# A change to a kernel

A Trainium2 kernel in Tile. Each change is traced through the code before it is run; then its result is given, and at the end why.

## The inputs

From the reference program:

~~~python
D_MODEL = 1024
BATCH = 1
SEQ = 1024
DEPTH = 2
MEM_TOKENS = 256
N_MIXERS = 2
MIX_WIDTH = 2 * D_MODEL
XATTN_WIDTH = MIX_WIDTH // 4
TOKEN_WIDTH = MIX_WIDTH - XATTN_WIDTH
XATTN_HEADS = 4
XATTN_HEAD_DIM = XATTN_WIDTH // XATTN_HEADS
S5_GROUP = 16
S5_STATE = 64
S5_GROUPS = TOKEN_WIDTH // S5_GROUP
GDN_HEAD_DIM = 128
GDN_V_HEADS = TOKEN_WIDTH // GDN_HEAD_DIM
GDN_QK_HEADS = GDN_V_HEADS // 2
GDN_QK_WIDTH = GDN_QK_HEADS * GDN_HEAD_DIM
CONV_WIDTH = 4
CHUNK = 64
NORM_EPS = 1e-6
S5_IN = 2 * TOKEN_WIDTH + 2 * XATTN_WIDTH
GDN_IN = 2 * GDN_QK_WIDTH + TOKEN_WIDTH + 2 * GDN_V_HEADS + TOKEN_WIDTH + 2 * XATTN_WIDTH
kernel_name = "hybrid_s5_gdn_xattn_trunk"
_first_inputs = setup_inputs
_narrow_inputs = setup_inputs
~~~

## The kernel

This version passes the check below. Parts that the changes do not touch are left out, as marked.

~~~python
import math
from contextlib import ExitStack
from functools import partial
from itertools import cycle
import concourse.bass as bass
import concourse.tile as tile
from concourse import mybir
from concourse._compat import with_exitstack
from concourse.masks import make_identity
F32 = mybir.dt.float32
F32R = mybir.dt.float32r
I32 = mybir.dt.int32
AF = mybir.ActivationFunctionType
ALU = mybir.AluOpType
MUL, ADD, SUB = ALU.mult, ALU.add, ALU.subtract
AX = mybir.AxisListType.X
PSUM = bass.MemoryType.PSUM
# ... lines 18 to 20 left out
L = 1024
KD = 8
TAU = 8
NG = 96
def drain(steps):
    while True:
        try:
            next(steps)
        except StopIteration as e:
            return e.value
class Ordered:
    def __init__(self, tc, eng):
        self.tc, self.eng, self.on = tc, eng, False
    def pin(self, ins):
        return self.tc.keep_in_program_order(ins) if self.on else ins
    def matmul(self, *a, **kw):
        return self.pin(self.eng.matmul(*a, **kw))
    def transpose(self, *a, **kw):
        return self.pin(self.eng.transpose(*a, **kw))
class Kern:
    def __init__(self, tc, A, out):
        self.tc, self.nc, self.A, self.out = tc, tc.nc, A, out
        self.v, self.act, self.pe, self.pool = self.nc.vector, self.nc.scalar, Ordered(tc, self.nc.tensor), self.nc.gpsimd
        self.n = 0
    def tl(self, pool, shape, name, dt=F32, bufs=None):
        kw = {"bufs": bufs} if bufs else {}
        return pool.tile(list(shape), dt, name=name, tag=name, **kw)
    def once(self, pool, shape, name, dt=F32):
        self.n += 1
        return pool.tile(list(shape), dt, name=f"{name}_{self.n}", bufs=1)
    def dma(self, out, in_):
        self.nc.sync.dma_start(out=out, in_=in_)
    def tt(self, out, a, b, op, eng=None):
        (eng or self.v).tensor_tensor(out=out, in0=a, in1=b, op=op)
# ... lines 55 to 59 left out
    def stt(self, out, a, s, b, op0, op1):
        self.v.scalar_tensor_tensor(out=out, in0=a, scalar=s, in1=b, op0=op0, op1=op1)
    def split(self, src, hi, lo, eng=None):
# ... lines 63 to 77 left out
        for _ in range(3):
# ... lines 79 to 86 left out
        mm(ps, lhsT=wh, rhs=rh, start=start, stop=False)
        mm(ps, lhsT=wh, rhs=rl, start=False, stop=False)
        mm(ps, lhsT=wl, rhs=rh, start=False, stop=stop)
    def weight(self, src, cols=128, nk=8):
        ring = next(self.rings)
        raw = ring.tile([128, nk, cols], F32, name="wraw", tag="wraw")
        hi = ring.tile([128, nk, cols], F32R, name="whi", tag="whi")
        lo = ring.tile([128, nk, cols], F32R, name="wlo", tag="wlo")
        with self.tc.high_priority(offset=self.ahead):
# ... lines 96 to 98 left out
    def project(self, pieces, rhs, n=512, m=128):
        return drain(self.project_by_k(pieces, rhs, n, m))
    def project_by_k(self, pieces, rhs, n=512, m=128):
        at = (lambda c, k, s: rhs[k][c][:, s]) if isinstance(rhs, list) else (lambda c, k, s: rhs[c][:, k, s])
        toks = rhs[0][0].shape[1] if isinstance(rhs, list) else rhs[0].shape[2]
        nh = toks // n
        ps = [self.pp.tile([128, n], F32, name="pp", tag="pp") for _ in range(nh)]
        K = sum(p.shape[1] for p in pieces)
        k = 0
        for p in pieces:
            hi, lo = self.weight(p, cols=p.shape[2], nk=p.shape[1])
            for j in range(p.shape[1]):
                yield
                for h in range(nh):
                    s = slice(h * n, h * n + n)
                    self.mm3(ps[h][0:m], (hi[:, j], lo[:, j]), (at(0, k, s), at(1, k, s)),
                             k == 0, k == K - 1)
                k += 1
        return ps
    def constants(self, cp):
# ... lines 119 to 127 left out
        self.late = []
        for nm, shape in (("mnw", (128, 2, 8)), ("nw", (128, 2, 8)), ("fnw", (128, 8)),
                          ("s5_d", (16, 96)), ("b_glu", (128, 12)), ("conv_w", (128, 24, 4)),
                          ("gnw", (128, 1))):
            t = self.once(cp, shape, nm)
            if nm not in ("mnw", "nw"):
                self.late.append((t, nm))
            setattr(self, nm, t)
    def square_sum(self, wp, acc, x, first, bufs=2, eng=None):
# ... lines 137 to 145 left out
    def rstd_cols(self, wp, acc, nch, name):
        nt = acc.shape[1] // 128
        ss = self.pa.tile([128, 512], F32, name="ps_a", tag="ps_a")
# ... lines 149 to 154 left out
    def on_partitions(self, wp, cols, name):
        out = []
        nt = cols.shape[1]
        for t0 in range(0, nt, 4):
            n = min(4, nt - t0)
            rb = self.pa.tile([128, 512], F32, name="ps_a", tag="ps_a")
# ... lines 161 to 164 left out
            out.append(rb[:, 0:128 * n])
        return out
    def rows_to(self, dst, halves):
        o = 0
        for r in halves:
            self.act.copy(dst[:, o:o + r.shape[1]], r)
            o += r.shape[1]
    def weighted(self, x, w, hi, lo):
        self.act.activation(hi, x, AF.Copy, scale=w)
        self.stt(lo, x, w, hi.bitcast(F32), MUL, SUB)
    def memory_inputs(self, wp):
        mt = self.memT = self.once(wp, (128, 8, 256), "memT")
        with self.tc.high_priority(offset=5000):
            self.dma(self.mnw, self.A["mnw"])
            self.act.copy(self.once(wp, (128, 1), "table"), self.ones[:, 0:1])
            for k in range(0, 8, 2):
                self.dma(mt[:, k:k + 2], self.A["memT"][k:k + 2].rearrange("k p t -> p k t"))
    def memory_norm(self, wp):
        acc = self.once(wp, (128, 256), "macc")
# ... lines 184 to 190 left out
        self.mrow = self.once(wp, (128, 256), "mrow")
        self.rows_to(self.mrow, self.on_partitions(wp, mcol, "mn"))
    def memory(self, layer, wp):
        mt = self.memT
        hh, hl = self.tl(wp, (128, 8, 256), "mh", F32R), self.tl(wp, (128, 8, 256), "ml", F32R)
        for k in range(8):
            self.weighted(mt[:, k], self.mnw[:, layer, k:k + 1], hh[:, k], hl[:, k])
        if layer == 0:
            self.memory_norm(wp)
        for ct in range(8):
            ps, = self.project([self.A["w_kv"][layer, ct]], (hh, hl), n=256)
            t = self.tl(wp, (128, 256), "kvt", bufs=2)
            self.tt(t, ps, self.mrow, MUL)
            if ct >= 4:
                pt = self.pa.tile([128, 512], F32, name="ps_a", tag="ps_a")
                for b in range(2):
                    self.pe.transpose(pt[:, 128 * b:128 * b + 128], t[:, 128 * b:128 * b + 128], self.ident)
                t = self.tl(wp, (128, 256), "kvu", bufs=2)
                self.act.copy(t, pt[:, 0:256])
            self.dma(self.kvd[layer][ct], t)
    def scaled(self, out, ps, rb, fn=None):
        n = ps[0].shape[1]
        for i, p in enumerate(ps):
            s = slice(n * i, n * i + n)
            with self.tc.high_priority(offset=self.ahead):
                self.tt(out[:, s], p, rb[:, s], MUL)
        if fn is not None:
# ... lines 218 to 227 stand in the diff
        kv = []
        for o in (0, 4):
            raw = self.tl(ap, (128, 256), f"kvr{o}")
            self.dma(raw, self.kvd[layer][o + h])
            kv.append([self.tl(ap, (128, 256), f"kv{o}{i}", F32R) for i in "hl"])
            self.split(raw, *kv[-1])
        (kh, kl), (vh, vl) = kv
        q, sg = self.tl(ap, (128, 512), "q"), self.tl(ap, (128, 512), "sg")
        self.dma(q, self.qx[h][:, hs])
        self.dma(sg, self.gx[h][:, hs])
        qh, ql = self.tl(ap, (128, 512), "qh", F32R), self.tl(ap, (128, 512), "ql", F32R)
        self.split(q, qh, ql)
        pr = self.tl(ap, (128, 4, 256), "pr")
        mx, sm = self.tl(ap, (128, 4), "mx"), self.tl(ap, (128, 4), "sm")
        for t2 in range(2):
            sc = self.pa.tile([128, 2, 256], F32, name="ps_a", tag="ps_a")
            for j in range(2):
                t = 2 * t2 + j
                s = slice(128 * t, 128 * t + 128)
# ... lines 247 to 249 left out
            self.ts(m, m, -scale, MUL)
            for j in range(2):
                t = 2 * t2 + j
                self.act.activation(pr[:, t], sc[:, j], AF.Exp, bias=mx[:, t:t + 1], scale=scale,
# ... lines 254 to 257 left out
        yield
        ph, pl = self.tl(ap, (128, 2, 512), "ph", F32R), self.tl(ap, (128, 2, 512), "pl", F32R)
        for b in range(2):
            pt = self.pa.tile([128, 512], F32, name="ps_a", tag="ps_a")
            for t in range(4):
                self.pe.transpose(pt[:, 128 * t:128 * t + 128], pr[:, t, 128 * b:128 * b + 128], self.ident)
            self.act.copy(ph[:, b], pt)
            self.tt(pl[:, b], pt, ph[:, b].bitcast(F32), SUB)
        po = self.pa.tile([128, 512], F32, name="ps_a", tag="ps_a")
        for b in range(2):
            d = slice(128 * b, 128 * b + 128)
# ... lines 269 to 271 left out
        self.dma(dst[:, hs], yx)
        yield
    def s5_parameters(self, pool, tmp):
        nc, v, tt, ts, stt, A = self.nc, self.v, self.tt, self.ts, self.stt, self.A
        f = math.factorial
        def T(shape=(128, NG), dt=F32):
            return self.once(tmp, shape, "s5t", dt)
        def P(name, shape=(128, NG)):
            t = self.once(pool, shape, "s5" + name)
            setattr(self, "s5" + name, t)
            return t
        lr, li, ls = T(), T(), T()
        self.dma(lr, A["lam_re"])
        self.dma(li, A["lam_im"])
        self.dma(ls, A["log_step"].broadcast_to([128, NG]))
        sgn, nsgn = P("sgn", (128, 1)), P("nsgn", (128, 1))
# ... lines 288 to 290 left out
        def exp(x):
            xc, m, r, p, e = T(), T(), T(), T(), T(dt=I32)
# ... lines 293 to 295 left out
            ts(m, m, MAGIC, SUB)
            stt(r, m, -0.693359375, xc, MUL, ADD)
            stt(r, m, 2.12194440e-4, r, MUL, ADD)
            ts(p, r, 1.0 / 5040, MUL)
            for k in (720, 120, 24, 6, 2, 1):
                stt(p, p, 1.0 / k, r, ADD, MUL)
# ... lines 302 to 305 left out
            stt(p, x, lo, p, ALU.is_ge, MUL)
            return p
        dt = exp(ls)
        x, th, k, r = T(), T(), T(), T()
# ... lines 310 to 313 left out
        ts(k, k, MAGIC, SUB)
# ... lines 315 to 401 left out
        for nm, src in (("fh", fh), ("fe", e)):
            dst = P(nm, (128, 12, 4))
# ... lines 404 to 411 left out
    def s5_groups(self, wp, steps):
        def T(name, shape, bufs=None):
            return self.tl(wp, shape, name, F32, bufs)
        def load(ct):
            U[ct] = T("U", (128, 8, 128))
            self.dma(U[ct].rearrange("p g k -> p (g k)"), self.ud[ct].rearrange("t (h g) k -> (t h) (g k)", g=8))
# ... lines 418 to 446 left out
        slot = {0: [(scan, 1, 0)], 2: [(maps, 2, 0)], 5: [(out, 0), (load, 2), (inputs, 3)], 6: [(powers, 3, 0)],
                8: [(scan, 1, 1), (rotate, 2)], 11: [(maps, 2, 1), (response, 2)], 12: [(powers, 3, 1)]}
        for ct in range(-3, 12):
# ... lines 450 to 454 left out
        drain(steps)
    def s5_powers(self, ct, hf, wp, bc):
        tt = self.tt
        def T(name, shape, bufs=None):
# ... lines 459 to 465 left out
        def mt(t, k):
# ... lines 467 to 478 left out
        p1 = self.pa.tile([128, 4, 128], F32, name="ps_a", tag="ps_a")
# ... lines 480 to 483 left out
        p2 = self.pa.tile([128, 128], F32, name="ps_a", tag="ps_a")
# ... lines 485 to 490 left out
    def s5_rotations(self, ct, wp):
        act, tt = self.act, self.tt
        ke, E = self.tl(wp, (128, 4, 128), "ke", F32, 1), self.tl(wp, (128, 2, 4, 128), "E", F32, 1)
# ... lines 494 to 497 left out
        act.activation(rn, kf, AF.Copy, bias=MAGIC)
        self.stt(kf, rn, MAGIC, kf, SUB, SUB)
        tt(kf, kf, ke, SUB)
        act.activation(rn, kf, AF.Copy, bias=MAGIC)
# ... lines 502 to 504 left out
        act.activation(kf, kf, AF.Sin, scale=SC)
        act.activation(rn, rn, AF.Sin, bias=self.s5hp, scale=-SC)
        both = []
        for hf in range(2):
# ... lines 509 to 513 left out
    def s5_scan(self, ct, hf, wp, U, R, wb):
        v, act, pe, tt = self.v, self.act, self.pe, self.tt
        ga = 8 * ct + 4 * hf
        er, ei = R[:, 0], R[:, 1]
        def T(name, shape, bufs=None):
# ... lines 519 to 524 left out
        pv = self.pa.tile([128, 4, 128], F32, name="ps_a", tag="ps_a")
# ... lines 526 to 545 left out
        py = self.pa.tile([128, 4, 128], F32, name="ps_a", tag="ps_a")
# ... lines 547 to 554 left out
    def layer1(self):
        tc, A = self.tc, self.A
        P = partial(tc.tile_pool, reuse_waits="tile")
        with P(name="h1", bufs=1) as hp:
            h = self.hidden(hp)
            with P(name="s5p", bufs=1, side="right") as sp:
                with P(name="s5tmp", bufs=1, side="right") as tmp, P(name="mem", bufs=1, side="right") as mp:
# ... lines 562 to 564 left out
                    with P(name="ld1", bufs=1, side="right") as wp:
# ... lines 566 to 584 left out
                        for i in range(2):
                            drain(self.s5_input(i, h, wp))
# ... lines 587 to 591 left out
                        for i in range(2, 4):
                            drain(self.s5_input(i, h, wp))
                with P(name="s5w", bufs=2, side="right") as wp:
                    tiles = iter([partial(self.s5_input, i, h) for i in range(4, 12)] +
                                 [partial(self.s5_gate, i, h) for i in range(12)] +
                                 [partial(self.attention_input, i, h) for i in range(8)])
                    def steps():
                        for one in range(25):
                            yield from next(tiles)(wp)
# ... lines 601 to 616 left out
            with P(name="pj", bufs=2, side="right") as pw:
                todo = list(tiles)
                for i, one in enumerate(todo):
                    drain(one(pw))
# ... lines 621 to 626 left out
        for ct in range(12):
# ... lines 628 to 650 left out
        with P(name="yo", bufs=1, side="right") as yp, P(name="x1", bufs=1, side="right") as xp:
# ... lines 652 to 654 left out
            for half in range(2):
# ... lines 656 to 661 left out
                for ct in range(KD):
# ... lines 663 to 671 left out
                    self.stt(lo, per(x), w, hi.bitcast(F32), MUL, SUB)
# ... lines 673 to 684 left out
    def s5_input(self, i, h, wp):
        ps = yield from self.project_by_k([self.A["s5_w_in"][i]], h)
        t = self.tl(wp, (128, L), "pj")
        self.scaled(t, ps, h[2])
        self.dma(self.ud[i].rearrange("t c k -> c t k"), t.rearrange("c (t k) -> c t k", t=TAU))
    def s5_gate(self, i, h, wp):
        ps = yield from self.project_by_k([self.A["s5_w_in"][12 + i]], h)
        t = self.tl(wp, (128, L), "pj")
        self.scaled(t, ps, h[2], AF.Silu)
        self.dma(self.gate[i], t)
    def attention_input(self, i, h, wp):
        ps = yield from self.project_by_k([self.A["s5_w_in"][24 + i // 2 + 4 * (i % 2)]], h)
        t = self.tl(wp, (128, L), "pj")
        self.scaled(t, ps, h[2], AF.Silu if i % 2 else None)
        self.dma((self.gx if i % 2 else self.qx)[i // 2], t)
    def gdn_scalars(self, sp, wp, h):
        v, act, pe, tt, ts, stt, A = self.v, self.act, self.pe, self.tt, self.ts, self.stt, self.A
        def P(name):
            t = self.once(sp, (128, 8, 12), "g" + name)
            setattr(self, "g" + name, t)
            return t
        def T():
            return self.once(wp, (128, 8, 12), "gt")
        w2 = self.w_ab
        ps = [self.pp.tile([128, 512], F32, name="pp", tag="pp") for _ in range(2)]
        for k in range(KD):
            for i, p in enumerate(ps):
                s = slice(512 * i, 512 * i + 512)
# ... lines 713 to 717 left out
        ab, cross = self.once(wp, (24, L), "ab"), self.once(wp, (24, L), "ab")
        for i, p in enumerate(ps):
            s = slice(512 * i, 512 * i + 512)
            act.copy(cross[:, s], p[32:56])
            tt(ab[:, s], p[0:24], cross[:, s], ADD)
        tt(ab, ab, h[2][0:24], MUL)
        pt = self.pa.tile([128, 512], F32, name="ps_a", tag="ps_a")
        for c in range(8):
            pe.transpose(pt[:, 24 * c:24 * c + 24], ab[:, 128 * c:128 * c + 128], self.ident[0:24, 0:24])
        src = pt[:, 0:192].rearrange("p (c h) -> p c h", c=8)
        al, db = self.once(wp, (128, 12), "al"), self.once(wp, (128, 12), "db")
        self.dma(al, A["a_log"].broadcast_to([128, 12]))
        self.dma(db, A["dt_bias"].broadcast_to([128, 12]))
        def bc(t):
            return t.unsqueeze(1).broadcast_to([128, 8, 12])
        x, e, u, l, g = T(), T(), T(), T(), T()
        tt(x, src[:, :, 0:12], bc(db), ADD)
        act.activation(e, x, AF.Abs)
        act.activation(e, e, AF.Exp, scale=-1.0)
        act.activation(al, al, AF.Exp)
        ts(u, e, 1.0, ADD)
        act.activation(l, u, AF.Ln)
        stt(g, u, -1.0, e, ADD, SUB)
        v.reciprocal(out=u, in_=u)
        tt(g, g, u, MUL)
        tt(l, l, g, SUB)
        stt(x, x, 0.0, l, ALU.max, ADD)
        stt(g, x, -1.0, bc(al), MUL, MUL)
        be = P("be")
        act.activation(be, src[:, :, 12:24], AF.Sigmoid)
        tri, sel = self.once(wp, (128, 128), "tri"), self.once(wp, (128, 128), "sel")
        self.pool.affine_select(out=tri, in_=self.ones, pattern=[[1, 128]], compare_op=ALU.is_ge, fill=0.0,
                                base=0, channel_multiplier=-1)
        self.pool.affine_select(out=sel, in_=self.ones, pattern=[[0, 128]], compare_op=ALU.is_ge, fill=0.0,
                                base=-127, channel_multiplier=1)
        pg = self.pa.tile([128, 512], F32, name="ps_a", tag="ps_a")
        flat = lambda t: t.rearrange("p c h -> p (c h)")
        pe.matmul(pg[:, 0:96], lhsT=tri, rhs=flat(g), start=True, stop=True)
        G, eG, dl, eL = P("G"), P("eG"), P("dl"), P("eL")
        act.copy(flat(G), pg[:, 0:96])
        pl = self.pa.tile([128, 512], F32, name="ps_a", tag="ps_a")
        pe.matmul(pl[:, 0:96], lhsT=sel, rhs=flat(G), start=True, stop=True)
        act.activation(flat(eL), pl[:, 0:96], AF.Exp)
# ... lines 761 to 766 stand in the diff
        self.pe.transpose(pr[0:96, 0:128], t.rearrange("p c h -> p (c h)"), self.ident)
        sb = self.once(wp, (96, 128), "rows")
# ... lines 769 to 776 stand in the diff
        for j in range(1, 4):
            self.stt(o, x[:, j:j + L], self.conv_w[:, ct, j:j + 1], o, MUL, ADD)
        self.act.activation(o, o, AF.Silu)
        self.dma(self.qkv[ct], o)
        return o
    def token_major(self, wp, ct, o):
        for c4 in range(2):
            pt = self.pa.tile([128, 4, 128], F32, name="ps_a", tag="ps_a")
            for j in range(4):
                c = 4 * c4 + j
                self.pe.transpose(pt[:, j], o[:, 128 * c:128 * c + 128], self.ident)
            if ct >= 6:
                kt = self.tl(wp, (128, 4, 128), "ktt")
                self.act.copy(kt, pt)
# ... lines 791 to 795 left out
    def gdn_norms(self, sp, wp):
        tt, ts, act = self.tt, self.ts, self.act
        var = self.once(wp, (128, 8, 12), "nv")
        ts(var, self.ssq, EPS, ADD)
        y = self.rsqrt(wp, var, (128, 8, 12), "qk")
        self.rq, self.rk = self.once(sp, (128, 8, 6), "rq"), self.once(sp, (128, 8, 6), "rk")
        ts(self.rq, y[:, :, 0:6], 128 ** -0.5, MUL)
        ts(self.rk, y[:, :, 6:12], 1.0, MUL)
        rk2 = self.rk.unsqueeze(3).broadcast_to([128, 8, 6, 2])
        v4 = lambda t: t.rearrange("p c (h e) -> p c h e", e=2)
        br = self.once(wp, (128, 8, 12), "br")
        tt(v4(br), v4(self.gbe), rk2, MUL)
        self.rows(wp, br, self.Brow)
        self.nbr, self.dlr = self.once(sp, (128, 8, 12), "nbr"), self.once(sp, (128, 8, 12), "dlr")
        self.stt(self.nbr, br, -1.0, self.geG, MUL, MUL)
        tt(v4(self.dlr), v4(self.gdl), rk2, MUL)
    def g_tiles(self, gp):
        once, v = self.once, self.v
        self.negm = once(gp, (128, 128), "negm")
# ... lines 815 to 822 stand in the diff
        cs = slice(128 * c, 128 * c + 128)
        kq = self.tl(gp, (128, 3, 2, 128), "kq")
# ... lines 825 to 850 stand in the diff
        self.dma(self.ATd[c, hf], AT)
# ... lines 852 to 858 stand in the diff
                pe.transpose(pt[:, h], MT[:, h0 + h], self.ident)
            h1 = slice(h0, h0 + n)
# ... lines 861 to 886 stand in the diff
            s = slice(32 * b, 32 * b + 32)
            self.dma(N[s, :, s], self.Dn[c // 2][c % 2, b, h6].rearrange("h j i -> j h i"))
        for b in range(2):
# ... lines 890 to 895 stand in the diff
                pe.matmul(y[a:a + 32, h], lhsT=Lm[b:b + 32, h, a:a + 32], rhs=N[b:b + 32, h, b:b + 32],
                          start=True, stop=True, tile_position=(b, a))
# ... lines 898 to 903 stand in the diff
                      tile_position=(0, 0))
            pe.matmul(z[32:64, h], lhsT=Y1[0:32, h], rhs=T64[0:32, h, 0:32], start=True, stop=True,
                      tile_position=(0, 32))
            pe.matmul(z[64:96, h], lhsT=T22[64:96, h], rhs=Y1[64:96, h], start=True, stop=True,
                      tile_position=(64, 64))
# ... lines 909 to 928 stand in the diff
        cs = slice(128 * c, 128 * c + 128)
        sh = (128, 6, 128)
        h6 = slice(6 * hf, 6 * hf + 6)
        S = self.S
        def two(n=(4, 2)):
            return [self.pa.tile([128, 4, 128], F32, name="ps_a", tag="ps_a") for _ in n]
        def parts(ps):
            return ((slice(0, 4), ps[0]), (slice(4, 6), ps[1][:, 0:2]))
        def col(t):
            return t[:, c, h6].unsqueeze(2).broadcast_to([128, 6, 128])
        first, last = c == 0, c == 7
        kq = None if first else self.load_kq(c, hf, gp)
        AT, N, vT = (self.tl(gp, sh, nm) for nm in ("AT", "N", "vT"))
        self.dma(N, self.Nd[c, hf])
        self.dma(AT, self.ATd[c, hf])
# ... lines 944 to 947 left out
        def state(i):
            ps = two()
            for j in range(3):
                h = 6 * hf + 2 * j
                pe.matmul(ps[j // 2][:, 2 * (j % 2):2 * (j % 2) + 2], lhsT=kq[:, j, i], rhs=S[:, h:h + 2],
                          start=True, stop=True)
            return ps
        r = self.tl(gp, sh, "r")
        ps = two()
# ... lines 957 to 960 left out
        if not first:
            ps = state(0)
            for h in range(6):
                stt(r[:, h], ps[h // 4][:, h % 4], self.nbr[:, c, 6 * hf + h:6 * hf + h + 1], r[:, h], MUL, ADD)
        ps = two()
        for h in range(6):
            pe.matmul(ps[h // 4][:, h % 4], lhsT=N[:, h], rhs=r[:, h], start=True, stop=True)
        vn = self.tl(gp, sh, "vn")
        vd = None if last else self.tl(gp, sh, "vd")
        for s, p in parts(ps):
            if not last:
                tt(vd[:, s], p, col(self.dlr)[:, s], MUL)
            act.copy(vn[:, s], p)
        o = self.tl(gp, sh, "o", bufs=3)
        if not first:
            ps = state(1)
            for h in range(6):
                act.activation(o[:, h], ps[h // 4][:, h % 4], AF.Copy,
                               scale=self.geG[:, c, 6 * hf + h:6 * hf + h + 1])
        if not last:
# ... lines 981 to 984 left out
            if first:
                for s, p in parts(ps):
                    act.copy(S[:, h6][:, s], p)
            for h in range(0 if first else 6):
                q = 6 * hf + h
                stt(S[:, q], S[:, q], self.geL[:, c, q:q + 1], ps[h // 4][:, h % 4], MUL, ADD)
        ps = two()
        for h in range(6):
            pe.matmul(ps[h // 4][:, h % 4], lhsT=AT[:, h], rhs=vn[:, h], start=True, stop=True)
        for s, p in parts(ps):
            if first:
                act.copy(o[:, s], p)
# ... lines 997 to 999 left out
    def g_norm(self, c, hf, o, gp):
        act, pe, tt, ts = self.act, self.pe, self.tt, self.ts
        cs = slice(128 * c, 128 * c + 128)
# ... lines 1003 to 1006 left out
        rq = self.rq[:, c, 3 * hf:3 * hf + 3].unsqueeze(2).broadcast_to([128, 3, 2])
# ... lines 1008 to 1011 left out
        y = self.rsqrt(gp, ss, (128, 6), "on")
        y2 = y.rearrange("p (j e) -> p j e", e=2)
        tt(y2, y2, rq, MUL)
        tt(o, o, y.unsqueeze(2).broadcast_to([128, 6, 128]), MUL)
        oT = self.tl(gp, (128, 6, 128), "oT")
        for h0, n in ((0, 4), (4, 2)):
            ps = self.pa.tile([128, 4, 128], F32, name="ps_a", tag="ps_a")
            for h in range(n):
                pe.transpose(ps[:, h], o[:, h0 + h], self.ident)
            act.activation(oT[:, h0:h0 + n], ps[:, 0:n], AF.Copy, scale=self.gnw)
        self.dma(self.oT[6 * hf:6 * hf + 6, :, cs].rearrange("t p k -> p t k"), oT)
    def out2_inputs(self, half, yp, *pools):
        hs = slice(512 * half, 512 * half + 512)
        y = self.half_tiles(yp, 512, lambda i: 1)
        for i, k in enumerate([12, 13, 14, 15] + list(range(12))):
# ... lines 1027 to 1037 left out
    def out2(self, half, y, wp):
        n = 512
        hs = slice(n * half, n * half + n)
        acc = self.tl(wp, (128, n), "facc")
        xo = []
        for ct in range(KD):
            w = self.A["w_out"][1, ct]
            pieces = w[:, 0:8], w[:, 8:16]
            x = self.tl(wp, (128, n), "xr", bufs=2)
            k = slice(n // TAU * half, n // TAU * (half + 1))
            self.dma(x.rearrange("p (t k) -> p t k", t=TAU),
                     self.x1[ct].rearrange("p (t k) -> p t k", t=TAU)[:, :, k])
            xo.append(self.tl(wp, (128, n), f"xo{ct}"))
# ... lines 1051 to 1055 left out
            if half == 1 and ct == KD - 1:
                self.last_column(wp, pieces, y, add, xo, acc)
            else:
                add(self.project(pieces, y)[0], slice(0, n))
            yield
        if half == 0:
            s = slice(0, n)
            rb, = self.on_partitions(wp, self.rstd_cols(wp, acc, 1024, "fn"), "fn")
            self.out_scale(wp, xo, rb, half, s)
            yield
    def last_column(self, wp, pieces, y, add, xo, acc):
        w = [self.weight(p) for p in pieces]
        blocks = slice(0, 256), slice(256, 512)
        ps = [self.pp.tile([128, 256], F32, name="pp", tag="pp") for _ in blocks]
        def products(b, half):
            for k in range(8 * half, 8 * half + 8):
                hi, lo = (t[:, k % 8] for t in w[half])
                self.mm3(ps[b], (hi, lo), [t[:, blocks[b]] for t in y[k]], k == 0, k == 15)
        products(0, 0)
        products(0, 1)
        add(ps[0], blocks[0])
        products(1, 0)
        col = self.rstd_cols(wp, acc[:, blocks[0]], 1024, "fn")
        products(1, 1)
        rb = self.on_partitions(wp, col, "fn")[0]
        add(ps[1], blocks[1])
        col = self.rstd_cols(wp, acc[:, blocks[1]], 1024, "fn")
        self.out_scale(wp, xo, rb, 1, blocks[0])
        self.out_scale(wp, xo, self.on_partitions(wp, col, "fn")[0], 1, blocks[1])
    def out_scale(self, wp, xo, rb, half, s):
        o = slice(512 * half + s.start, 512 * half + s.stop)
        n = s.stop - s.start
        r = self.tl(wp, (128, n), "fr")
        self.act.copy(r, rb)
        for k in range(KD):
            if k % 3 == 2:
                self.act.activation(xo[k][:, s], xo[k][:, s], AF.Copy, scale=self.fnw[:, k:k + 1])
                self.tt(xo[k][:, s], xo[k][:, s], r, MUL, self.pool)
            else:
                self.stt(xo[k][:, s], xo[k][:, s], self.fnw[:, k:k + 1], rb, MUL, MUL)
            (self.nc.scalar if k % 2 else self.nc.sync).dma_start(out=self.out[k][:, o], in_=xo[k][:, s])
    def layer2(self, st, h):
        tc, A = self.tc, self.A
        P = partial(tc.tile_pool, reuse_waits="tile")
        gs = ExitStack()
        sp = gs.enter_context(P(name="gs", bufs=1, side="right"))
# ... lines 1102 to 1108 stand in the diff
                    o = self.conv(ct, h, wp)
                    if before:
                        self.token_major(tp, *before)
                    before = ct, o
                self.token_major(tp, *before)
            with P(name="gn", bufs=1, side="right") as np_:
# ... lines 1115 to 1143 stand in the diff
        steps = iter([(c, hf) for c in range(8) for hf in range(2)])
        with P(name="at2", bufs=1, side="right") as ap:
            attend = self.chain(self.attention(1, hd, half, ap, self.yT2[hd])
                                for half in range(2) for hd in range(4))
            pending = []
            def step():
                pending.append(self.g_step(*next(steps), gp))
                return norm if len(pending) > 1 else lambda: None
            def norm():
                self.g_norm(*pending.pop(0), gp)
            for g in range(4, 12):
                after = step()
                if g < 8:
                    next(attend)
                self.gate_tile(g, h, ap)
                after()
                if g < 8:
                    next(attend)
# ... lines 1162 to 1164 left out
            yp = o2.enter_context(P(name="o2y", bufs=1))
            for i in range(4):
                next(attend)
# ... lines 1168 to 1170 left out
                next(attend)
                after()
        wp = o2.enter_context(P(name="o2w", bufs=1))
        fill = self.out2(0, y, wp)
        for i in range(6):
            after = step()
            if i:
                next(fill)
# ... lines 1179 to 1181 left out
        with P(name="o2z", bufs=1, side="right") as y2p:
            y = self.out2_inputs(1, y2p, (yp, 3), (y2p, 2))
            last = self.out2(1, y, wp)
            for gen in (fill, fill, fill, last, last, fill):
                next(gen)
            for _ in last:
# ... lines 1188 to 1191 left out
    def chain(gens):
        for g in gens:
            yield from g
    def build(self):
        tc = self.tc
        with ExitStack() as st:
            E = st.enter_context
            dr = E(tc.tile_pool(name="dram", bufs=1, space=DRAM))
            def D(name, n, shape=(128, L)):
# ... lines 1201 to 1203 left out
            self.yT = dr.tile([16, 128, L], F32, name="yT")
            self.x1, self.gate2 = D("x1", 8), D("gate2", 12)
            self.yT2 = dr.tile([4, 128, L], F32, name="yT2")
            self.qkvd = dr.tile([24, 128, L], F32, name="qkv")
            self.qkv = [self.qkvd[i] for i in range(24)]
            self.kt = dr.tile([8, 128, 6, 128], F32, name="ktok")
            self.oT = dr.tile([12, 128, L], F32, name="oTd")
            self.kvd = [D(f"kv{i}", 8, (128, 256)) for i in range(2)]
            self.qx, self.gx = D("qx", 4), D("gx", 4)
            self.Grow, self.Brow = (dr.tile([96, 128], F32, name=n) for n in ("Grow", "Brow"))
            self.Dm, self.Dn, self.Dt = (D(n, 4, (2, 4, 12, 32, 32)) for n in ("Dm", "Dn", "Dt"))
            self.ATd, self.Nd = (dr.tile([8, 2, 128, 6, 128], F32, name=n) for n in ("ATd", "Nd"))
            cp = E(tc.tile_pool(name="const", bufs=1))
            self.ring = E(tc.tile_pool(name="ring", bufs=2))
            self.rings = cycle([self.ring])
            self.pp = E(tc.tile_pool(name="pp", bufs=4, space=PSUM))
            self.pa = E(tc.tile_pool(name="pa", bufs=4, space=PSUM))
            self.wlo_eng, self.ahead, self.wq = self.v, 600, self.nc.scalar
# ... lines 1222 to 1224 left out
def tile_trunk(ctx, tc, A, out):
    Kern(tc, A, out).build()
def _layout(I):
    import numpy as np
    I = {k: np.asarray(v) for k, v in I.items()}
# ... lines 1230 to 1234 left out
    w5, wg = I["s5_w_in"][0], I["gdn_w_in"][0]
# ... lines 1236 to 1240 left out
    ct = [I[n][0].transpose(2, 0, 1) for n in ("s5_c_re", "s5_c_im")]
# ... lines 1242 to 1267 left out
def _program(arrays):
# ... lines 1269 to 1271 left out
    A = {k: nc.dram_tensor(f"in_{k}_dram", a.shape, mybir.dt.from_np(a.dtype), kind="ExternalInput").ap()
# ... lines 1273 to 1285 left out
~~~

## The check

Each version is built for the chip and then run in the instruction-level simulator with its race detector on. The run must end, and the outputs must be finite and agree with the reference within bounds. A version can fail by a data race, a semaphore race, a deadlock, NaN or inf, wrong values, a read of memory that it has not written, or a refusal by the build. The simulator fills memory that was never written with NaN and refuses most reads of bytes that still belong to an earlier tile. Tile gives a tile its slot at its first write; tiles of one tag take their slots in the order in which the code first writes them, while other ready work may be reordered; a deadlock over slots is found when the kernel is built.

## Change 1, to the kernel above

~~~diff
--- before.py
+++ after.py
@@ -218,10 +218,11 @@
             self.act.activation(out, out, fn)
     def attention_inputs(self, h, wq, wg, rhs, wp):
         def one(w, dst, fn):
+            ps = yield from self.project_by_k([w], rhs)
             t = self.tl(wp, (128, L), "pj")
-            self.scaled(t, self.project([w], rhs), rhs[2], fn)
+            self.scaled(t, ps, rhs[2], fn)
             self.dma(dst, t)
-        return [partial(one, wq, self.qx[h], None), partial(one, wg, self.gx[h], AF.Silu)]
+        return [one(wq, self.qx[h], None), one(wg, self.gx[h], AF.Silu)]
     def attention(self, layer, h, half, ap, dst):
         scale = 128 ** -0.5
         hs = slice(512 * half, 512 * half + 512)
@@ -761,6 +762,7 @@
         tt(flat(dl), pl[:, 0:96], flat(G), SUB)
         act.activation(dl, dl, AF.Exp)
         act.activation(eG, G, AF.Exp)
+        act.mul(P("nG"), G, -1.0)
         self.rows(wp, G, self.Grow)
     def rows(self, wp, t, dst):
         pr = self.pa.tile([128, 512], F32, name="ps_a", tag="ps_a")
@@ -769,8 +771,10 @@
         self.act.copy(sb, pr[0:96, 0:128])
         self.dma(dst, sb)
     def conv(self, ct, h, wp):
-        ps = self.project([self.A["g_w_in"][ct]], h)
-        x, o = self.tl(wp, (128, L + 3), "cx"), self.tl(wp, (128, L), "co")
+        return drain(self.conv_by_k(ct, h, wp))
+    def conv_by_k(self, ct, h, wp):
+        ps = yield from self.project_by_k([self.A["g_w_in"][ct]], h)
+        x, o = self.tl(wp, (128, L + 3), "cx", bufs=2), self.tl(wp, (128, L), "pj")
         self.v.memset(x[:, 0:3], 0.0)
         self.scaled(x[:, 3:3 + L], ps, h[2])
         self.ts(o, x[:, 0:L], self.conv_w[:, ct, 0:1], MUL)
@@ -815,8 +819,8 @@
         v.memset(self.negm, 0.0)
         self.pool.affine_select(out=self.negm, in_=self.negm, pattern=[[1, 128]], compare_op=ALU.is_ge,
                                 fill=-1e30, base=0, channel_multiplier=-1)
-        self.Nb = [once(gp, (128, 6, 128), "N") for _ in range(2)]
-        self.T64 = [once(gp, (64, 6, 64), "T64") for _ in range(2)]
+        self.Nb = [once(gp, (128, 6, 128), "N") for _ in range(4)]
+        self.T64 = [once(gp, (64, 6, 64), "T64") for _ in range(4)]
         for t in self.Nb + self.T64:
             self.pool.memset(t, 0.0)
     def load_kq(self, c, hf, gp):
@@ -825,26 +829,31 @@
         for i, t0 in ((0, 6), (1, 0)):
             self.dma(kq[:, :, i], self.qkvd[t0 + 3 * hf:t0 + 3 * hf + 3, :, cs].rearrange("t p k -> p t k"))
         return kq
-    def g_scores(self, c, hf, gp):
-        act, pe, tt, stt = self.act, self.pe, self.tt, self.stt
+    def g_decay(self, c, hf, gp):
         sh = (128, 6, 128)
         kq = self.load_kq(c, hf, gp)
         E, Eb = self.tl(gp, sh, "E"), self.tl(gp, sh, "Eb")
         r0 = 12 * c + 6 * hf
         for t, src in ((E, self.Grow), (Eb, self.Brow)):
             self.dma(t, src[r0:r0 + 6, :].unsqueeze(0).broadcast_to([128, 6, 128]))
+        self.tt(E, E, self.negm.unsqueeze(1).broadcast_to([128, 6, 128]), ADD)
         for h in range(6):
-            stt(E[:, h], E[:, h], self.gG[:, c, 6 * hf + h:6 * hf + h + 1], self.negm, SUB, ADD)
-        act.activation(E, E, AF.Exp)
-        tt(Eb, Eb, E, MUL, self.pool)
-        AT, MT = self.tl(gp, sh, "AT"), self.tl(gp, sh, "MT")
-        for j in range(3):
-            ps = self.pa.tile([128, 2, 128], F32, name="ps_a", tag="ps_a")
-            pe.matmul(ps, lhsT=kq[:, j, 0], rhs=kq[:, j], start=True, stop=True)
-            rk = self.rk[:, c, 3 * hf + j:3 * hf + j + 1]
-            e2 = slice(2 * j, 2 * j + 2)
-            for i, (o, e) in enumerate(((MT, Eb), (AT, E))):
-                stt(o[:, e2], ps[:, i].unsqueeze(1).broadcast_to([128, 2, 128]), rk, e[:, e2], MUL, MUL)
+            q = 6 * hf + h
+            self.act.activation(E[:, h], E[:, h], AF.Exp, bias=self.gnG[:, c, q:q + 1])
+        self.tt(Eb, Eb, E, MUL)
+        return kq, E, Eb
+    def g_scores(self, c, hf, gp, kq, E, Eb):
+        for js in ((0, 1), (2,)):
+            ps = self.pa.tile([128, 2, 2, 128], F32, name="ps_a", tag="ps_a")
+            for j in js:
+                self.pe.matmul(ps[:, j % 2], lhsT=kq[:, j, 0], rhs=kq[:, j], start=True, stop=True)
+            for j in js:
+                q = 3 * hf + j
+                self.act.activation(kq[:, j], ps[:, j % 2], AF.Copy, scale=self.rk[:, c, q:q + 1])
+        MT, AT = Eb, E
+        for i, t in enumerate((MT, AT)):
+            t = t.rearrange("p (j e) i -> p j e i", e=2)
+            self.tt(t, kq[:, :, i].unsqueeze(2).broadcast_to([128, 3, 2, 128]), t, MUL)
         for b in range(4):
             s = slice(32 * b, 32 * b + 32)
             self.dma(self.Dm[c // 2][c % 2, b, 6 * hf:6 * hf + 6].rearrange("h j i -> j h i"), MT[s, :, s])
@@ -852,7 +861,7 @@
         return MT
     def g_lower(self, MT, gp):
         act, pe = self.act, self.pe
-        Lm = self.tl(gp, (128, 6, 96), "L", bufs=12)
+        Lm = self.tl(gp, (128, 6, 96), "L", bufs=11)
         for h0, n in ((0, 4), (4, 2)):
             pt = self.pa.tile([128, 4, 128], F32, name="ps_a", tag="ps_a")
             for h in range(n):
@@ -861,26 +870,30 @@
             act.copy(Lm[32:64, h1, 0:32], pt[32:64, 0:n, 0:32])
             act.copy(Lm[64:128, h1], pt[64:128, 0:n, 0:96])
         return Lm
-    def g_blocks(self, pair, gp):
+    def g_blocks(self, half, gp):
         n = 96
-        M, N = self.tl(gp, (n, 32, 32), "XM", bufs=1), self.tl(gp, (n, 32, 32), "XN", bufs=1)
+        M, N = self.tl(gp, (n, 2, 32, 32), "XM", bufs=1), self.tl(gp, (n, 2, 32, 32), "XN", bufs=1)
         flat = "c b h j i -> (c b h) (j i)"
-        self.dma(M.rearrange("p j i -> p (j i)"), self.Dm[pair].rearrange(flat))
+        for q in range(2):
+            self.dma(M[:, q].rearrange("p j i -> p (j i)"), self.Dm[2 * half + q].rearrange(flat))
         self.pool.memset(N, 0.0)
-        self.v.memset(N.rearrange("p a b -> p (a b)")[:, 0:1024:33], 1.0)
+        for q in range(2):
+            self.v.memset(N[:, q].rearrange("p a b -> p (a b)")[:, 0:1024:33], 1.0)
         for m in range(31, 0, -1):
             w = 32 - m
-            t = self.tl(gp, (n, 256), "XT", bufs=1)[:, 0:m * w].rearrange("p (j i) -> p j i", i=w)
-            self.tt(t, M[:, 0:m, m:m + 1].broadcast_to([n, m, w]),
-                    N[:, m:m + 1, m:32].broadcast_to([n, m, w]), MUL)
-            self.tt(N[:, 0:m, m:32], N[:, 0:m, m:32], t, SUB)
-        T = self.tl(gp, (n, 32, 32), "XM", bufs=1)
-        self.act.copy(T, N.rearrange("p j i -> p i j"))
-        for dst, src in ((self.Dn, N), (self.Dt, T)):
-            self.dma(dst[pair].rearrange(flat), src.rearrange("p j i -> p (j i)"))
+            t = self.tl(gp, (n, 512), "XT", bufs=1)[:, 0:2 * m * w].rearrange("p (q j i) -> p q j i", j=m, i=w)
+            self.tt(t, M[:, :, 0:m, m:m + 1].broadcast_to([n, 2, m, w]),
+                    N[:, :, m:m + 1, m:32].broadcast_to([n, 2, m, w]), MUL)
+            self.tt(N[:, :, 0:m, m:32], N[:, :, 0:m, m:32], t, SUB)
+            yield
+        T = self.tl(gp, (n, 2, 32, 32), "XM", bufs=1)
+        for q in range(2):
+            self.act.copy(T[:, q], N[:, q].rearrange("p j i -> p i j"))
+            for dst, src in ((self.Dn, N), (self.Dt, T)):
+                self.dma(dst[2 * half + q].rearrange(flat), src[:, q].rearrange("p j i -> p (j i)"))
     def g_inverse(self, c, hf, gp, Lm):
         act, pe = self.act, self.pe
-        N, T64 = self.Nb[hf], self.T64[hf]
+        N, T64 = self.Nb[2 * (c % 2) + hf], self.T64[2 * (c % 2) + hf]
         T22 = self.tl(gp, (128, 6, 32), "T22")
         h6 = slice(6 * hf, 6 * hf + 6)
         for b in range(4):
@@ -890,6 +903,7 @@
             s = slice(32 * b, 32 * b + 32)
             self.dma(T64[s, :, s], self.Dt[c // 2][c % 2, b, h6].rearrange("h i j -> i h j"))
         self.dma(T22[64:96], self.Dt[c // 2][c % 2, 2, h6].rearrange("h i j -> i h j"))
+        yield
         y = self.pa.tile([128, 6, 32], F32, name="ps_a", tag="ps_a")
         for h in range(6):
             for a, b in ((0, 32), (64, 96)):
@@ -898,6 +912,7 @@
         Y1 = self.tl(gp, (128, 6, 32), "Y1")
         for a in (0, 64):
             act.copy(Y1[a:a + 32], y[a:a + 32])
+        yield
         z = self.pa.tile([128, 6, 32], F32, name="ps_a", tag="ps_a")
         for h in range(6):
             pe.matmul(z[0:32, h], lhsT=T64[0:32, h, 0:32], rhs=Y1[0:32, h], start=True, stop=True,
@@ -909,20 +924,79 @@
         act.mul(N[0:32, :, 32:64], z[0:32], -1.0)
         act.mul(N[64:96, :, 96:128], z[64:96], -1.0)
         act.mul(T64[32:64, :, 0:32], z[32:64], -1.0)
+        yield
         y2 = self.pa.tile([128, 6, 64], F32, name="ps_a", tag="ps_a")
         for h in range(6):
             pe.matmul(y2[0:64, h], lhsT=Lm[64:128, h, 0:64], rhs=N[64:128, h, 64:128], start=True, stop=True,
                       tile_position=(64, 0))
         Y2 = self.tl(gp, (64, 6, 64), "Y2")
         act.copy(Y2, y2[0:64])
+        yield
         z2 = self.pa.tile([128, 6, 64], F32, name="ps_a", tag="ps_a")
         for h in range(6):
             pe.matmul(z2[0:64, h], lhsT=T64[:, h], rhs=Y2[:, h], start=True, stop=True, tile_position=(0, 0))
         act.mul(N[0:64, :, 64:128], z2[0:64], -1.0)
         self.dma(self.Nd[c, hf], N)
+    def g_units(self, h, wp, gp):
+        A = self.A
+        units = [(c, hf) for c in range(8) for hf in range(2)]
+        decay, mt, low, inv = {}, {}, {}, {}
+        def prepare(u):
+            decay[u] = self.g_decay(*units[u], gp)
+        def scores(u):
+            mt[u] = self.g_scores(*units[u], gp, *decay.pop(u))
+        def lower(u):
+            low[u] = self.g_lower(mt.pop(u), gp)
+        def blocks(i):
+            if i not in inv:
+                inv[i] = self.g_blocks(i[1], gp)
+            next(inv[i], None)
+        def load(u):
+            inv[u] = self.g_inverse(*units[u], gp, low.pop(u))
+            next(inv[u])
+        def inverse(u):
+            next(inv[u], None)
+        at = {}
+        def put(t, what, arg):
+            at.setdefault(t, []).append(partial(what, arg))
+        for u in range(16):
+            put(7 * u - 6, prepare, u)
+            put(7 * u, scores, u)
+            put(7 * u + 4, lower, u)
+            i = u % 8
+            s = 84 + 6 * i if u < 8 else 140 + 5 * i
+            put(s - 5, load, u)
+            for j in range(4):
+                put(s + 3 * j, inverse, u)
+        for half, s in ((0, 52), (1, 108)):
+            for i in range(32):
+                put(s + 3 * i // 4, blocks, ("b", half))
+        light = [one for hd in range(4) for one in
+                 self.attention_inputs(hd, A["g_w_in"][36 + hd], A["g_w_in"][40 + hd], h, wp)]
+        light += [self.gate_by_k(g, h, wp) for g in range(4)]
+        tiles = [self.conv_by_k(ct, h, wp) for ct in range(12, 19)] + light
+        tiles += [self.conv_by_k(ct, h, wp) for ct in range(19, 24)]
+        def steps():
+            for one in tiles:
+                yield from one
+        go = steps()
+        for t in range(-8, 0):
+            for what in at.pop(t, ()):
+                what()
+            next(go)
+        self.pe.on = True
+        for t in range(0, 1 + max(at)):
+            for what in at.pop(t, ()):
+                what()
+            next(go, None)
+        drain(go)
+        self.pe.on = False
     def gate_tile(self, g, h, wp):
+        drain(self.gate_by_k(g, h, wp))
+    def gate_by_k(self, g, h, wp):
+        ps = yield from self.project_by_k([self.A["g_w_in"][24 + g]], h)
         t = self.tl(wp, (128, L), "pj")
-        self.scaled(t, self.project([self.A["g_w_in"][24 + g]], h), h[2], AF.Silu)
+        self.scaled(t, ps, h[2], AF.Silu)
         self.dma(self.gate2[g], t)
     def g_step(self, c, hf, gp):
         act, pe, tt, ts, stt = self.act, self.pe, self.tt, self.ts, self.stt
@@ -1102,7 +1176,7 @@
         self.ssq = self.once(sp, (128, 8, 12), "ssq")
         with P(name="gtmp", bufs=1, side="right") as wp:
             self.gdn_scalars(sp, wp, h)
-        with P(name="cv", bufs=2, side="right") as wp:
+        with P(name="cv", bufs=3, side="right") as wp:
             with P(name="tm", bufs=2, side="right") as tp:
                 before = None
                 for ct in range(12):
@@ -1115,29 +1189,7 @@
                 self.gdn_norms(sp, np_)
             with P(name="g1", bufs=2, side="right") as gp:
                 self.g_tiles(gp)
-                units = [[(c, hf) for c in (2 * p, 2 * p + 1) for hf in range(2)] for p in range(4)]
-                fills = [[partial(self.conv, ct, h, wp) for ct in range(12 + 3 * p, 15 + 3 * p)] for p in range(4)]
-                fills += [[], []]
-                for hd in range(4):
-                    fills[hd + 1] += self.attention_inputs(hd, A["g_w_in"][36 + hd], A["g_w_in"][40 + hd], h, wp)
-                fills[4] += [partial(self.gate_tile, g, h, wp) for g in range(1)]
-                fills[5] += [partial(self.gate_tile, g, h, wp) for g in range(1, 4)]
-                Lm = {}
-                for p in range(6):
-                    mt, lag = [], []
-                    fill = iter(fills[p])
-                    if 0 < p < 5:
-                        self.g_blocks(p - 1, gp)
-                    for i in range(5):
-                        if i < 4 and p < 4:
-                            mt.append((units[p][i], self.g_scores(*units[p][i], gp)))
-                        if i and p < 4:
-                            u, m = mt.pop(0)
-                            Lm[u] = self.g_lower(m, gp)
-                        next(fill, lambda: None)()
-                        if i < 4 and p >= 2:
-                            u = units[p - 2][i]
-                            self.g_inverse(*u, gp, Lm.pop(u))
+                self.g_units(h, wp, gp)
         g2 = ExitStack()
         gp = g2.enter_context(P(name="g2", bufs=2, side="right"))
         self.S = self.once(gp, (128, 12, 128), "S")
~~~

### Trace

**Step 1. Inventory, in the diff's order.**
- `attention_inputs`: `one` becomes a generator over `project_by_k`; tags `pj` and `pp`.
- `gdn_scalars`: adds `act.mul(P("nG"), G, -1.0)`, a [128,8,12] tile named `gnG`.
- `conv`: split into `conv_by_k`; `cx` with bufs=2, and `o` moves from tag `co` to `pj`.
- `g_tiles`: four `N` and four `T64` instead of two.
- `g_scores`: split into `g_decay` and `g_scores`; `ps` becomes [128,2,2,128], `kq` is overwritten, and `MT, AT = Eb, E`.
- `g_lower`: tag `L` goes from 12 slots to 11.
- `g_blocks`: takes a half (two pairs) and yields 31 times; tags `XM`, `XN`, `XT` double.
- `g_inverse`: four yields; buffers indexed by `2 * (c % 2) + hf`.
- `g_units`: new time table with `self.pe.on = True`; `gate_by_k` becomes a generator.
- `layer2`: `cv` gets bufs=3; the old pair loop goes.

**Step 2. `gnG`.** Does the name match its reader? `setattr(self, "g" + name, t)` with "nG" gives `gnG`, and `g_decay` reads `self.gnG[:, c, q:q + 1]`, a [128,1] bias. The write follows `act.copy(flat(G), ...)`. The argument to Exp is row + negm − G, the same sum as before, so masked entries still give 0. Closed.

**Step 3. `g_scores` in PSUM.** The tile is 2·2·128 = 512 fp32, which is one 2 KiB bank. For js=(0,1) two single matmuls with start=True write disjoint columns, 0–255 and 256–511. The second clears bits, not data, as the Trainium skill says on PSUM, and neither accumulates afterwards. The scaling then writes `kq[:, j]` after the matmul that read it. The product uses `kq[:, :, i]` as [128,3,128] broadcast to [128,3,2,128], against `t` viewed [128,3,2,128]. Shapes agree. i=0 is the MT half with Eb, i=1 the AT half with E, matching the old pairs.

**Step 4. `g_blocks` counting.** `range(31, 0, -1)` gives 31 yields, so the 32nd `next` runs the tail. Half 0 is called at 52 + 3·i//4: i=0 at 52, i=16 at 64, i=31 at 75. Scores of units 0–7 run at 0, 7, …, 49, so every `Dm` write precedes. Loads of those units begin at 84−5 = 79, after the `Dn` and `Dt` stores at 75. Half 1: scores 56–105, blocks 108–131, loads from 135. At m=16, `XT` uses 2·16·16 = 512 columns, the full width. The order holds.

**Step 5. `g_inverse` counting.** `load` stops after the DMAs. Then `inverse` j=0 does y and Y1, j=1 does z, j=2 does y2, j=3 does z2 and the store. Times are s, s+3, s+6, s+9. For u=0, s=84: y at 84, z at 87, y2 at 90, z2 at 93. `Lm` is read by y and last by y2 (`lhsT=Lm[64:128, h, 0:64]`), so unit 0 frees its `L` slot only after t=90. Unit 1 (s=90) frees its slot after 96. `Nb` index is u mod 4: u=4 loads at 103, after u=0 ends at 93. That part closes.

**Step 6. Do 11 slots of `L` suffice?** `lower(u)` runs at 7u+4: u=0 at 4, u=5 at 39, u=10 at 74, u=11 at 81, u=12 at 88, u=13 at 95. Units 0–10 fill all 11 slots. At 81 `lower(11)` needs a twelfth while no inverse has begun (the first y is at 84). Its `act.copy(Lm[32:64, h1, 0:32], ...)` must therefore be delayed until y2 of unit 0, which the code writes later, at 90. A delay alone need not stop the build, as other ready work may pass. The question is what stays held meanwhile.

**Step 7. What the delayed copies hold.** `lower(11)` writes two `ps_a` tiles, for (0,4) and (4,2). The only readers of each are the two copies into `Lm`, and both groups wait for the `L` slot. So two of the four slots of `pa` (`bufs=4`) stay taken from 81 on. What needs `ps_a` after that, in code order:
- t=84: `inverse(0)` y, then `scores(12)` with two tiles. Their readers, Y1 and the `kq` scalings, need no `L` slot. They pass through the remaining two slots.
- t=87: z of unit 0, released by the three `act.mul` lines.
- t=88: `lower(12)`, two more `pt` tiles. Its `Lm` is the thirteenth, behind the twelfth in its tag, so its copies wait as well. All four `ps_a` slots are now held.
- t=90: y2 of unit 0 needs a `ps_a` slot, and none can be freed.

The circle: the copies of units 11 and 12 wait for an `L` slot; the slot waits for y2 of unit 0; y2 waits for a `ps_a` slot; the slots wait for those copies.

**Step 8. Can reordering escape it?** Could y2 of unit 0 be moved before `lower(12)`? Tiles of one tag are first written in code order, and y2's `ps_a` comes after both `pt` tiles of unit 12. The `pe.on = True` pin, set before t=0, puts the PE instructions in the same order. Could another `L` slot come free? Unit 1 needs its y2 at 96 and later units later still. Could fills use up or release `pa`? `project_by_k` takes tag `pp`, so no. At `at[88]` could y2 stand earlier? `put(s + 3 * j, inverse, u)` with j=2 gives 90 exactly. The circle has no exit.

**Step 9. Remaining places.** The `conv` output `o` in `pj` is held over one later conv by `token_major`; bufs=3 covers it. Yields number 24 tiles × 8 = 192; the first eight `next(go)` cannot exhaust them and later ones carry a default. `N` and `T64` are zeroed by the memset loop over all eight. The total SBUF sum cannot be formed from the printed lines; dropping `AT` and `MT` here offsets much of the growth.

**Step 10. Weighing.** Scores, blocks and inverse indices hold up. The slot circle between tag `L` with 11 slots and `ps_a` with 4 arises on every schedule, and it should be found when the kernel is built, before any value is computed. The forecast is a deadlock.

Verdict before the run: it deadlocks (chance of passing: 4 in 100).

### Result

The version deadlocked.

~~~text
DeadlockException: Deadlock detected!
Tile cx_12919 (needed by I-12921, InstMemset from kernel.py::778) is waiting for a slot of tag 'cx' (without tag= or offset=, a tile's tag is its name) of pool 'cv' (bufs=2); all of that tag's slots are held by cx_12571, cx_12757.
Tile L_11105 (needed by I-11111, InstTensorCopy from kernel.py::870) is waiting for a slot of tag 'L' (without tag= or offset=, a tile's tag is its name) of pool 'g1' (bufs=11); all of that tag's slots are held by L_10099, L_10203, L_10288, L_10392, L_10496, L_10613, L_10737, L_10862, L_10989, L_9891, L_9995.
Tile whi_11630 (needed by I-11633, InstTensorCopy from kernel.py::63) is waiting for a slot of tag 'whi' (without tag= or offset=, a tile's tag is its name) of pool 'ring' (bufs=2); all of that tag's slots are held by whi_11262, whi_11455.
Tile ps_a_11273 (needed by I-11274, InstMatmult from kernel.py::37) is waiting for a slot of tag 'ps_a' (without tag= or offset=, a tile's tag is its name) of pool 'pa' (bufs=4); all of that tag's slots are held by ps_a_11106, ps_a_11113, ps_a_11237, ps_a_11244.
Tile wraw_12024 (needed by I-12027, InstDMACopy from kernel.py::96) is waiting for a slot of tag 'wraw' (without tag= or offset=, a tile's tag is its name) of pool 'ring' (bufs=2); all of that tag's slots are held by wraw_11629, wraw_11841.
Tile T22_11460 (needed by I-11467, InstDMACopy from kernel.py::52) is waiting for a slot of tag 'T22' (without tag= or offset=, a tile's tag is its name) of pool 'g1' (bufs=2); all of that tag's slots are held by T22_11173, T22_11304.
Tile kq_11526 (needed by I-11527, InstDMACopy from kernel.py::52) is waiting for a slot of tag 'kq' (without tag= or offset=, a tile's tag is its name) of pool 'g1' (bufs=2); all of that tag's slots are held by kq_11181, kq_11333.
[cut]
~~~

## Trying a fix

Steps 6 to 8 found it. `L_11105` is unit 11's, with all 11 slots held; `ps_a_11106` and `ps_a_11113` are unit 11's, `ps_a_11237` and `ps_a_11244` unit 12's; `ps_a_11273` is unit 0's y2. That y2 must precede `lower(12)`. The message is cut.

~~~diff
--- before.py
+++ after.py
@@ -965,5 +965,5 @@
             put(7 * u + 4, lower, u)
             i = u % 8
-            s = 84 + 6 * i if u < 8 else 140 + 5 * i
+            s = 81 + 6 * i if u < 8 else 140 + 5 * i
             put(s - 5, load, u)
             for j in range(4):
~~~

Unit 0's y2 moves to 87, before `lower(12)` at 88. Units 11 to 15 still wait for an `L` slot, but the releases at 87, 93, 99, 105 and 111 each come before the next lower, so two `ps_a` slots keep moving. Load 0 at 76 still follows the stores at 75. No space is added. The unprinted SBUF total, which may already be too large, is the main risk left. Chance of passing: 83 in 100.

The patched version passed the check.

The run confirms that the version builds, ends and agrees with the reference; it was not run on a chip. The patch cures the fault and leaves the gap from the stores at 75 to the first load one tick instead of four. "That y2 must precede `lower(12)`" is too strong: by the code `bufs=12` for `L`, not run, would leave two `ps_a` slots for y2 at 90. The release at 111 serves unit 15, and no lower comes after that one.

## Why change 1 failed

The rule is that a stalled writer may wait for a slot only while the read that frees that slot can still get every slot that it needs itself, here a PSUM slot. It comes from the message and from first writes of a tag going in code order.

The earlier kernel had 12 `L` slots and inverted pair p−2 beside pair p, holding at most 8.

On a chip. The build stops while the instructions are being ordered, so no program exists and nothing reaches a chip.

The trace in hindsight. Step 7 decided it, by listing what the stalled copies hold in PSUM. Its times and the count in step 6 hold.

One slip stands in step 6: "no inverse has begun". `load(0)` starts `g_inverse` at 79; only its first matmuls come at 84. The cause is unaffected.

Step 8's pin rests on `keep_in_program_order`, whose body is not printed; the tag order alone carries the argument. Step 9's 192 yields rest on weight shapes in left-out lines. The failing run settles step 8's question whether reordering escapes the circle. The patched version passed, so the space total that step 9 left open fits.

To carry over. When a reordered schedule makes many tiles of one tag live at once, list for each allocation the time of the last read that frees a slot, and check that the stalled writers do not hold all the slots of any tag, in PSUM or in SBUF, from which that read still needs one.
